# Two-layer trunk with gated mixing, retention, feed-forward blocks and final norm

A Trainium2 kernel in Tile, and a series of changes to it. Each change is traced through the code, then its result is given.

The kernel runs 512 tokens of width 1024 through a gated mixing layer and a retention layer, each followed by a feed-forward block. For most of its matrix products the fp32 operands are split into `F32R` high and low parts, and `mm3` issues three matmuls per product into PSUM banks of the tags `acc` and `mis`. Weights arrive as `Raw` loads, are split into `wH` and `wL` pieces by `prep` and `lower` a few pieces ahead, and feed a list of steps; `seven` replaces eight block products by seven. Activations, values, scores and gates live in tiles of the tag `big`, which has 17 slots of 8 KiB. Generators in `pending` defer evacuation work to the `advance()` of later steps, and the scheduler derives semaphores and slot releases from each tile's reads and writes.

## The inputs

The reference program's inputs, by name, type and shape:

~~~text
x: float32 [1, 512, 1024]
norm_mix_g: float32 [2, 1024]
norm_ffn_g: float32 [2, 1024]
a_w_in: float32 [1, 1024, 4096]
a_b_in: float32 [1, 4096]
a_v_norm_g: float32 [1, 2048]
a_w_s: float32 [1, 8, 128, 128]
a_b_s: float32 [1, 8, 128]
a_w_out: float32 [1, 2048, 1024]
b_w_in: float32 [1, 1024, 6144]
b_head_norm_g: float32 [1, 2048]
b_w_out: float32 [1, 2048, 1024]
mlp_w1: float32 [2, 1024, 4096]
mlp_w2: float32 [2, 4096, 1024]
final_norm_g: float32 [1024]
~~~

## The kernel

This version passes the check below. Parts that the changes do not touch are left out, as marked.

~~~python
from contextlib import ExitStack
import numpy as np
import concourse.bass as bass
import concourse.tile as tile
from concourse import mybir
from concourse.masks import make_identity
from concourse._compat import with_exitstack
F32 = mybir.dt.float32
F32R = mybir.dt.float32r
I32 = mybir.dt.int32
AF = mybir.ActivationFunctionType
ALU = mybir.AluOpType
PSUM = bass.MemoryType.PSUM
P = 128
T = 512
D = 1024
KD = D // P
NT = T // P
FF = 4096
GW = 2048
H = 4
DK = 256
DV = 512
EPS = 1e-6
class Raw:
    def __init__(self, src, parts=1, adds=(), over=None):
        self.src, self.parts, self.tile, self.done = src, parts, None, 0
        self.adds, self.over, self.next, self.slot, self.split, self.uses = adds, over, None, None, 0, 0
        if over is not None:
            over.next = self
    def free(self):
        return self.split >= self.uses and (self.next is None or self.next.free())
class Piece:
    def __init__(self, raw, view, shape, raws=(), make=None, over=None):
        self.raws, self.view, self.shape = [raw, *raws], view, shape
        self.make, self.over = make, over
        self.src = self.hi = self.lo = None
def pieces_f(w, rows, cols):
    out = []
    for c in range(cols[0], cols[1], 256):
        raw = Raw(w[rows[0] : rows[1], c : c + 256].rearrange("(k p) n -> p k n", p=P))
        for i in range(2):
            out.append(Piece(raw, (slice(None), slice(None), slice(i * P, (i + 1) * P)), [P, 8, P]))
    return out
def pieces_t(w, rows, cols, parts=1):
    out = []
    for r in range(rows[0], rows[1], 512):
        raw = Raw(w[r : r + 512, cols[0] : cols[1]].rearrange("(k p) n -> p k n", p=P), parts)
        for i in range(2):
            out.append(Piece(raw, (slice(None), slice(2 * i, 2 * i + 2), slice(None)), [P, 2, 512]))
    return out
def pieces_o(w, rows, cols):
    out = []
    for c in range(cols[0], cols[1], 512):
        raw = Raw(w[rows[0] : rows[1], c : c + 512].rearrange("(k p) n -> p k n", p=P))
        for i in range(2):
            out.append(Piece(raw, (slice(None), slice(None), slice(i * 256, (i + 1) * 256)), [P, 4, 256]))
    return out
@with_exitstack
def trunk(ctx, tc, x, norm_mix_g, norm_ffn_g, a_w_in, a_b_in, a_v_norm_g, a_w_s, a_b_s, a_w_out,
# ... lines 61 to 63 left out
    keep = ctx.enter_context(tc.tile_pool(name="keep", bufs=1))
    wts = ctx.enter_context(tc.tile_pool(name="wts", bufs=3))
    bigp = ctx.enter_context(tc.tile_pool(name="bigp", bufs=17))
    work = ctx.enter_context(tc.tile_pool(name="work", bufs=2))
    psum = ctx.enter_context(tc.tile_pool(name="psum", bufs=6, space=PSUM))
    LOOK = 3
    extra = []
    def big(shape, dt, name):
        return bigp.tile(shape, dt, tag="big", name=name)
    def tmp(name, tag, bufs=2):
        return work.tile([P, T], F32, tag=tag, name=name, bufs=bufs)
    def zt(name):
        return tmp(name, "z", 4)
    def acc(name):
        return psum.tile([P, 512], F32, tag="acc", name=name, bufs=6)
    def mis(name):
        return psum.tile([P, 512], F32, tag="mis", name=name, bufs=2)
    def f32(ap):
        return ap.bitcast(F32)
    ident = keep.tile([P, P], F32, name="ident")
    onesr = keep.tile([P, P], F32R, name="onesr")
    rows = keep.tile([P, P], F32, name="rows")
    rows2 = keep.tile([16, P], F32, name="rows2")
    gT = keep.tile([P, 80], F32, name="gT")
    wide = keep.tile([P, D], F32, name="wide")
    rbc, r2bc = wide[:, 0:T], wide[:, T:D]
    r4 = keep.tile([P, NT], F32, name="r4")
    rh4 = keep.tile([P, NT], F32, name="rh4")
    ssqv = keep.tile([P, NT, 4], F32, name="ssqv")
    rs4 = keep.tile([P, NT], F32, name="rs4")
    ssf = keep.tile([P, NT, 2], F32, name="ssf")
    ms0 = keep.tile([P, NT], F32, name="ms0")
    mhalf = keep.tile([P, NT], F32, name="mhalf")
    keep.tile([P, 336], F32, name="fill")
# ... lines 98 to 113 left out
    MIX, FFN, VG, HG, BU = 0, 16, 32, 48, 64
    order, steps, raws, pending = [], [], [], []
    pos = {"raw": 0, "piece": 0, "low": 0, "done": 0}
    def load_part(r):
        s = r.src.shape[1] // r.parts
        i = r.done
        nc.sync.dma_start(out=r.tile[:, i * s : (i + 1) * s, :], in_=r.src[:, i * s : (i + 1) * s, :])
        r.done += 1
    def place(r):
# ... lines 123 to 126 left out
        if used.count("own") < 2:
            r.slot = "own"
            return wts.tile(shape, F32, tag="raw", name=name, bufs=2)
# ... lines 130 to 151 left out
    def prep_tiles(i):
        p = order[i]
        p.hi = wts.tile(p.shape, F32R, tag="wH", name=f"wH{i}", bufs=4)
        p.lo = wts.tile(p.shape, F32R, tag="wL", name=f"wL{i}", bufs=3)
    def prep(upto, low=None):
        low = upto if low is None else low
        while pos["piece"] < min(upto, len(order)):
            p = order[pos["piece"]]
            if p.over is not None:
                lower(order.index(p.over) + 1)
            while any(raws.index(r) >= pos["raw"] for r in p.raws):
                load_raws()
                if any(raws.index(r) >= pos["raw"] for r in p.raws):
                    lower(pos["low"] + 1)
            prep_tiles(pos["piece"])
            p.src = p.make() if p.make else p.raws[0].tile[p.view]
            nc.scalar.copy(out=p.hi, in_=p.src)
            pos["piece"] += 1
        lower(low)
    def lower(low):
        while pos["low"] < min(low, len(order)):
            p = order[pos["low"]]
            nc.vector.tensor_sub(out=p.lo, in0=p.src, in1=f32(p.hi))
            for r in p.raws:
                r.split += 1
            pos["low"] += 1
            load_raws()
    def launch(g):
        if next(g, "end") != "end":
            pending.append(g)
    def advance():
        for g in list(pending):
            if next(g, "end") == "end":
                pending.remove(g)
    def flush():
        while pending:
            advance()
    def refill():
        n = pos["done"]
        prep(n + (LOOK if n >= 4 else 1), n + (LOOK - 1 if n >= 4 else 1))
    def step(fn, *ps):
        for p in ps:
            order.append(p)
            raws.extend(r for r in p.raws if r not in raws)
            for r in p.raws:
                r.uses += 1
        steps.append((fn, ps))
    def do(fn):
        step(lambda: fn())
    def mm3(ps, ah, al, bh, bl, start, stop, resumed=False):
        for i, (a, b) in enumerate(((ah, bh), (ah, bl), (al, bh))):
            nc.tensor.matmul(ps, lhsT=a, rhs=b, start=start and i == 0, stop=stop and i == 2, skip_group_check=resumed)
    state = {}
    def norm_chunk(k, gcol):
        norm_split(k, gcol)
        squares(k, gcol)
    def fresh_h(k):
        if k % 4 == 0:
            for h, n in ((hH, "hH"), (hL, "hL")):
                t = big([P, 4, T], F32R, f"{n}{k}")
                h[k : k + 4] = [t[:, i, :] for i in range(4)]
    def norm_split(k, gcol):
        fresh_h(k)
        g = gT[:, gcol + k : gcol + k + 1]
        nc.vector.tensor_scalar_mul(hH[k], xT[k], g)
        nc.vector.scalar_tensor_tensor(out=hL[k], in0=xT[k], scalar=g, in1=f32(hH[k]), op0=ALU.mult, op1=ALU.subtract)
    def squares(k, gcol):
        if k == 0:
            state["ssq"] = tmp(f"ssq{gcol}", "ssq", 1)
            nc.scalar.activation(state["ssq"], xT[k], AF.Square)
        else:
            sq = tmp(f"sq{gcol}_{k}", "sq")
            nc.scalar.activation(sq, xT[k], AF.Square)
            nc.gpsimd.tensor_tensor(out=state["ssq"], in0=state["ssq"], in1=sq, op=ALU.add)
    def rsqrt(dst, a, n):
        nc.gpsimd.tensor_tensor(out=dst, in0=a, in1=mhalf[:, 0:n], op=ALU.pow)
    def over_tokens(v):
        return v.unsqueeze(2).broadcast_to([P, NT, P])
    def by_token(v):
        return v.rearrange("p (n j) -> p n j", j=P)
    diag_mask = ident.unsqueeze(1).broadcast_to([P, NT, P])
    def split(src, name, low=nc.vector):
        tag = "uz" if src.shape[1] == T else "small"
        hi, lo = [work.tile(list(src.shape), F32R, tag=tag, name=f"{name}_{i}", bufs=2) for i in range(2)]
        nc.scalar.copy(out=hi, in_=src)
        low.tensor_tensor(out=lo, in0=src, in1=f32(hi), op=ALU.subtract)
        return hi, lo
    def stats(ssq, dst, scale, name):
        hi, lo = split(ssq, f"st_{name}", nc.gpsimd)
        yield
        ps = mis(f"st_{name}")
        nc.tensor.matmul(ps, lhsT=onesr, rhs=hi, start=True, stop=False)
        nc.tensor.matmul(ps, lhsT=onesr, rhs=lo, start=False, stop=True)
        own = tmp(f"own_{name}", "uz")
        a = work.tile([P, NT], F32, tag="ms", name=f"ms_{name}", bufs=2)
        nc.vector.tensor_tensor(out=by_token(own), in0=by_token(ps), in1=diag_mask, op=ALU.mult)
        nc.vector.tensor_reduce(out=a, in_=by_token(own), op=ALU.add, axis=mybir.AxisListType.X)
        nc.vector.tensor_scalar(out=a, in0=a, scalar1=scale, scalar2=EPS, op0=ALU.mult, op1=ALU.add)
        rsqrt(dst, a, NT)
        yield
    def spread(src, dst, name):
        d = []
        for part in split(src, f"sp_{name}"):
            dg = work.tile([P, T], F32R, tag="uz", name=f"dg{len(d)}_{name}", bufs=2)
            nc.vector.tensor_tensor(out=by_token(dg), in0=diag_mask, in1=over_tokens(f32(part)), op=ALU.mult)
            d.append(dg)
        yield
        ps = mis(f"bc_{name}")
        nc.tensor.matmul(ps, lhsT=onesr, rhs=d[0], start=True, stop=False)
        nc.tensor.matmul(ps, lhsT=onesr, rhs=d[1], start=False, stop=True)
        nc.scalar.copy(out=dst, in_=ps)
    def norm(name, wide=True, square=False):
        yield from stats(state["ssq"], r4, 1.0 / D, name)
        if wide:
            yield from spread(r4, rbc, name)
            if square:
                nc.scalar.activation(r2bc, rbc, AF.Square)
    def mm_f(p, ps, bH, bL, ks, last):
        for k in ks:
            mm3(ps, p.hi[:, k, :], p.lo[:, k, :], bH[k], bL[k], k == 0, k == last)
    def mm_o(p, t, ps, bH, bL):
        ts = slice(t * P, (t + 1) * P)
        for k in range(4):
            mm3(ps, p.hi[:, k, ts], p.lo[:, k, ts], bH[:, k, :], bL[:, k, :], k == 0, k == 3)
    def feat(p, bufs, evac, name, behind=None, bank=acc):
        def run(p):
            ps = bank(name)
            mm_f(p, ps, *bufs(), range(8), 7)
            advance()
            refill()
            if behind:
                behind()
            launch(evac(ps))
        step(run, p)
    def feat_late(p, q, bufs, evacs, name, cut, behind=None):
        def run(p, q):
            pa, pb = acc(f"{name}a"), acc(f"{name}b")
            flush()
            for ks in (range(cut), range(cut, 8)):
                for r, ps in ((p, pa), (q, pb)):
                    mm_f(r, ps, *bufs(), ks, 7)
            advance()
            refill()
            if behind:
                behind()
            launch(evacs[0](pa))
            launch(evacs[1](pb))
        step(run, p, q)
    def tokens(plist, bufs, evac, name, behind=None, last=None, banks=(acc,) * 4):
        accs = {}
        behind = behind or {}
        def one(i):
            def run(p):
                if i == 0:
                    for n in range(NT):
                        accs[n] = banks[n](f"{name}_{n}")
                aH, aL = bufs()
                for n in range(NT):
                    s = slice(n * P, (n + 1) * P)
                    for k in range(2):
                        kk = 2 * i + k
                        mm3(accs[n], aH[kk][:, s], aL[kk][:, s], p.hi[:, k, :], p.lo[:, k, :], kk == 0, kk == 7)
                advance()
                refill()
                if i in behind:
                    behind[i]()
                if i == 3:
                    for n in range(NT):
                        launch(evac(n, accs[n]))
            return run
        for i, p in enumerate(plist[:2] if last else plist):
            step(one(i), p)
        if last:
            step(lambda *ps: last(bufs, accs, evac, *ps), *plist[2:])
    def hs():
        return hH, hL
    win = a_w_in[0]
# ... lines 329 to 331 left out
    def load_x(b, h=None):
        s = slice(0, 256) if h is None else slice(h * P, (h + 1) * P)
        nc.sync.dma_start(out=xr2[b // 2][:, b % 2, :, s], in_=xb[:, :, b * 256 + s.start : b * 256 + s.stop])
    def load_a():
        bx["v"] = big([P, GW], F32, "bvb")
        nc.sync.dma_start(out=bx["v"], in_=a_b_in[0, GW : 2 * GW].partition_broadcast(P))
        bx["ws"] = big([P, 2, 8, P], F32, "ws")
        nc.sync.dma_start(out=bx["ws"][:, 0], in_=a_w_s[0].rearrange("g t s -> t g s"))
    def columns(src, lo, hi):
        n = hi - lo
        ps = mis(f"g_t{lo}")
        nc.tensor.transpose(ps[:, 0:n], src[0:n, :], ident[0:n, 0:n])
        nc.vector.tensor_copy(gT[:, lo:hi], ps[:, 0:n])
    def x_chunk(k, first=None):
        ps = (mis, acc)[k // 2 % 2](f"xt{k}")
        for n in range(NT):
# ... lines 348 to 369 left out
    def evac_v(j):
        def ev(n, ps):
            if n == 0:
                v_raw[j] = big([P, NT, 512], F32, f"v{j}")
            z, v = zt(f"vz{j}_{n}"), v_raw[j][:, n, :]
            nc.vector.scalar_tensor_tensor(out=z, in0=ps, scalar=r4[:, n : n + 1], in1=bx["v"][:, j * 512 : (j + 1) * 512], op0=ALU.mult, op1=ALU.add)
            nc.scalar.activation(v, z, AF.Gelu_apprx_tanh)
            nc.scalar.activation(z, v, AF.Square, accum_out=ssqv[:, n, j : j + 1])
            return iter(())
        return ev
    def v_stats():
        s = work.tile([P, NT], F32, tag="ms", name="ssv", bufs=2)
        a = work.tile([P, NT], F32, tag="ms2", name="msv", bufs=1)
        nc.vector.tensor_reduce(out=s, in_=ssqv, op=ALU.add, axis=mybir.AxisListType.X)
        nc.vector.tensor_scalar(out=a, in0=s, scalar1=1.0 / GW, scalar2=EPS, op0=ALU.mult, op1=ALU.add)
        rsqrt(rs4, a, NT)
        v_scale(0)
    def v_scale(j):
        for n in range(NT):
            v = v_raw[j][:, n, :]
            nc.scalar.activation(v, v, AF.Copy, scale=rs4[:, n : n + 1])
    def evac_u(f):
        def ev(ps):
            j, c = f // 4, f % 4
            if c == 0:
                gu[j] = big([P, 4, T], F32, f"gu{j}")
            z = zt(f"uz{f}")
            nc.vector.tensor_mul(z, ps, rbc)
            nc.scalar.activation(gu[j][:, c, :], z, AF.Gelu_apprx_tanh, bias=gT[:, BU + f : BU + f + 1])
            return iter(())
        return ev
    def gate(f):
# ... lines 402 to 423 left out
        launch(gen())
    def evac_x(gcol=None, scaled=False):
        def ev(i, ps):
            if scaled:
                t = tmp(f"xs{i}", "uz")
                nc.vector.tensor_mul(t, ps, r2bc)
                nc.vector.tensor_add(xT[i], xT[i], t)
            else:
                nc.vector.tensor_add(xT[i], xT[i], ps)
            if gcol is not None:
                norm_chunk(i, gcol)
        return ev
    def out_piece(p, i, h, name, gcol=None, between=None, behind=None, act=None, bank=acc, scaled=False):
        ev = evac_x(gcol, scaled)
        hi, lo = act or (yH, yL)
        def run(p):
            for t in range(2):
                ps = bank(f"{name}{h}_{i}{t}")
                mm_o(p, t, ps, hi[h], lo[h])
                if t == 1:
                    advance()
                    refill()
                    if behind:
                        behind()
                elif between:
                    between()
                ev(2 * i + t, ps)
        step(run, p)
    def nxt(g, times=1):
        return lambda: [next(g, None) for _ in range(times)]
    nrm = norm("mix0")
    vl = [pieces_t(win, (0, D), (GW + 512 * j, GW + 512 * (j + 1)), parts=4 if j == 0 else 1) for j in range(4)]
    accs0 = {}
    def two_chunks(i):
        prep(i + 2)
        for k in (2 * i + 2, 2 * i + 3):
            x_chunk(k)
        for k in (2 * i, 2 * i + 1):
            squares(k, MIX)
    def first_chunk(k):
        p = order[0]
        x_chunk(k, [lambda: nc.scalar.copy(out=p.hi[:, k, :], in_=p.raws[0].tile[:, k, :]),
                    lambda: nc.vector.tensor_sub(out=p.lo[:, k, :], in0=p.raws[0].tile[:, k, :], in1=f32(p.hi[:, k, :]))])
    def v0(i):
        def run(p):
            if i == 0:
                for n in range(NT):
                    accs0[n] = acc(f"v0_{n}")
            if i in (1, 2):
                two_chunks(i)
            for k in range(2):
                kk = 2 * i + k
                if i == 0 and k == 1:
                    two_chunks(0)
                if i == 3:
                    prep(5 + k)
                    if k == 0:
                        squares(6, MIX)
                        squares(7, MIX)
                    else:
                        next(nrm)
                wh, wl = p.hi[:, k, :], p.lo[:, k, :]
                for j, (h, w) in enumerate(((hH, wh), (hH, wl), (hL, wh))):
                    if kk == 0 and j == 1:
                        first_chunk(1)
                    for n in range(NT):
                        nc.tensor.matmul(accs0[n], lhsT=h[kk][:, n * P : (n + 1) * P], rhs=w, start=kk == 0 and j == 0, stop=kk == 7 and j == 2)
                if i == 2 and k == 0:
                    columns(rows, 16, 80)
            if i == 3:
                next(nrm)
                for n in range(NT):
                    launch(evac_v(0)(n, accs0[n]))
                next(nrm)
        return run
    for i, p in enumerate(vl[0]):
        step(v0(i), p)
    tokens(vl[1], hs, evac_v(1), "v1", banks=(acc, acc, mis, mis))
    tokens(vl[2], hs, evac_v(2), "v2", {0: nxt(nrm), 1: ws_prep})
    tokens(vl[3], hs, evac_v(3), "v3")
    ul = [pieces_f(win, (0, D), (512 * j, 512 * (j + 1))) for j in range(4)]
    ol = [pieces_o(a_w_out[0], (512 * j, 512 * (j + 1)), (0, D)) for j in range(4)]
    def U(j, i, f=None):
        feat(ul[j][i], hs, evac_u(4 * j + i), f"u{j}_{i}", (lambda: gate(f)) if f is not None else None)
    def O(j, i, f=None):
        out_piece(ol[j][i], i, j, "o", FFN if j == 3 else None, behind=(lambda: gate(f)) if f is not None else None)
    do(advance)
    U(0, 0)
# ... lines 512 to 559 left out
    def split_a(l, i):
        b = 6 + i // 4
        if i % 4 == 0:
            aH[b] = big([P, 4, T], F32R, f"aH{l}_{i}")
            aL[b] = big([P, 4, T], F32R, f"aL{l}_{i}")
        h, lo, a = aH[b][:, i % 4, :], aL[b][:, i % 4, :], aF[b][:, i % 4, :]
        nc.scalar.copy(out=h, in_=a)
        nc.vector.tensor_sub(out=lo, in0=a, in1=f32(h))
    def last_acts():
        return tuple([d[j][:, c, :] for j in (6, 7) for c in range(4)] for d in (aH, aL))
    def seven(w, row, col, a, dst, name, plan=range(7), behind={}):
        def part(i, j):
            r, c = row + 512 * i, col + 512 * j
            return w[r : r + 512, c : c + 512].rearrange("(k p) n -> p k n", p=P)
        t1 = Raw(part(0, 0), adds=[part(0, 1)])
        t2 = Raw(part(1, 1), adds=[part(1, 1)], over=t1)
        t4 = Raw(part(1, 0), adds=[part(1, 0)], over=t2)
        wraws = [Raw(part(0, 0)), t1, Raw(part(1, 0)), t2, Raw(part(1, 1)), Raw(part(0, 1), adds=[part(1, 1)]), t4]
        pl = [[Piece(r, (slice(None), slice(2 * i, 2 * i + 2), slice(None)), [P, 2, 512]) for i in range(2)] for r in wraws]
        parts, banks = {}, {}
        BANK = "acbacaa"
        FIRST = (0, 1, 2)
        OUT = [((0, 0), ALU.add), ((1, 1), ALU.add), ((0, 0), ALU.add), ((0, 1), ALU.subtract), ((0, 1), ALU.add), ((1, 1), ALU.subtract), ((1, 0), ALU.add)]
        def one(s, i):
            then = dict(zip(plan, plan[1:])).get(s)
            def run(p):
                bk = BANK[s]
                if i == 0 and s in FIRST:
                    banks[bk] = [acc(f"sm{name}{bk}{t}") for t in range(2)]
                for t in range(2):
                    for k in range(2):
                        kk = 2 * i + k
                        mm3(banks[bk][t], *parts[s](kk, t), p.hi[:, k, :], p.lo[:, k, :], s in FIRST and kk == 0, kk == 3, True)
                advance()
                refill()
                if i == 0 and then is not None:
                    parts[then] = a(then)
                if (s, i) in behind:
                    behind[s, i]()
                if i == 1:
                    (m, n), op = OUT[s]
                    for t in range(2):
                        v = dst[n][:, 2 * m + t, :]
                        if (n, m) in fresh:
                            nc.scalar.activation(v, banks[bk][t], AF.Copy, scale=1.0 if op == ALU.add else -1.0)
                        else:
                            nc.vector.tensor_tensor(out=v, in0=v, in1=banks[bk][t], op=op)
                    fresh.discard((n, m))
            return run
        def begin():
            parts[plan[0]] = a(plan[0])
        return t1, begin, [lambda s=s: [step(one(s, i), pl[s][i]) for i in range(2)] for s in plan]
    lo_t, hi_t = slice(0, T // 2), slice(T // 2, T)
    def half(v):
        return v.rearrange("p (k t) -> p k t", t=T // 2)
    def side_split(sp):
        return lambda k, t: tuple(sp[:, j, k, t * P : (t + 1) * P] for j in range(2))
    def side_acts(b, name):
        sums = {}
        def block(h, ts, c):
            return aF[b + h][:, 2 * c : 2 * c + 2, ts]
        def src(s, c):
            if s in (0, 2, 6):
                return block(*((0, lo_t), None, (1, lo_t), None, None, None, (1, hi_t))[s], c)
            if s == 1:
                sums["s", c] = half(tmp(f"sa{name}{c}", "uz"))
                nc.vector.tensor_sub(out=sums["s", c], in0=block(0, hi_t, c), in1=block(1, hi_t, c))
            elif s == 3:
                nc.vector.tensor_sub(out=sums["s", c], in0=sums["s", c], in1=block(0, lo_t, c))
            elif s == 4:
                nc.vector.tensor_add(out=sums["s", c], in0=sums["s", c], in1=block(1, lo_t, c))
            else:
                sums["d", c] = half(tmp(f"sd{name}{c}", "sq"))
                nc.vector.tensor_sub(out=sums["d", c], in0=block(0, lo_t, c), in1=block(0, hi_t, c))
                return sums["d", c]
            return sums["s", c]
        def make(s):
            sp = big([P, 2, 4, T // 2], F32R, f"sp{name}{s}")
            for c in range(2):
                v = src(s, c)
                hi, lo = sp[:, 0, 2 * c : 2 * c + 2, :], sp[:, 1, 2 * c : 2 * c + 2, :]
                nc.scalar.copy(out=hi, in_=v)
                nc.vector.tensor_sub(out=lo, in0=v, in1=f32(hi))
            return side_split(sp)
        return make
    def side_h(gcol, name):
        sums = {}
        def g(k):
            return gT[:, gcol + k : gcol + k + 1]
        def scaled(c, k0, ts):
            t = half(sums["all"][:, 2 + c, :])
            for i in range(2):
                k = k0 + 2 * c + i
                nc.scalar.activation(t[:, i, :], xT[k][:, ts], AF.Copy, scale=g(k))
            return t
        def combine(out, c, k0, ts, t):
            for i in range(2):
                k = k0 + 2 * c + i
                nc.vector.scalar_tensor_tensor(out=out[:, i, :], in0=xT[k][:, ts], scalar=g(k), in1=t[:, i, :], op0=ALU.mult, op1=ALU.subtract)
        def make(s):
            if s in (0, 2, 6):
                k0, t0 = ((0, 0), None, (4, 0), None, None, None, (4, 2))[s]
                return lambda k, t: tuple(v[k0 + k][:, (t0 + t) * P : (t0 + t + 1) * P] for v in (hH, hL))
            sp = big([P, 2, 4, T // 2], F32R, f"sp{name}{s}")
            for c in range(2):
                hi, lo = sp[:, 0, 2 * c : 2 * c + 2, :], sp[:, 1, 2 * c : 2 * c + 2, :]
                if s == 1:
                    if c == 0:
                        sums["all"] = big([P, 4, T], F32, f"sa{name}")
                    v = half(sums["all"][:, c, :])
                    combine(v, c, 0, hi_t, scaled(c, 4, hi_t))
                elif s == 5:
                    v = scaled(c, 0, hi_t)
                    combine(v, c, 0, lo_t, v)
                else:
                    v = half(sums["all"][:, c, :])
                    combine(v, c, 0 if s == 3 else 4, lo_t, v)
                if s == 3:
                    nc.scalar.activation(hi, v, AF.Copy, scale=-1.0)
                    nc.vector.scalar_tensor_tensor(out=lo, in0=v, scalar=-1.0, in1=f32(hi), op0=ALU.mult, op1=ALU.subtract)
                else:
                    nc.scalar.copy(out=hi, in_=v)
                    nc.vector.tensor_sub(out=lo, in0=v, in1=f32(hi))
            return side_split(sp)
        return make
    fresh = set()
    def dense(l, hooks):
        pl = pieces_f(mlp_w1[l], (0, D), (0, 1024))
        do(lambda: extra.append(big([P, 2048], F32, f"more{l}")))
        feat_late(pl[0], pl[1], hs, (evac_n(l, 0, 0), evac_n(l, 0, 1)), f"up{l}0", 7)
        for i in range(2, 8):
            feat(pl[i], hs, evac_n(l, 0, i), f"up{l}0_{i}", hooks.get(i))
        for q in range(3):
            pl = pieces_f(mlp_w1[l], (0, D), (1024 * (q + 1), 1024 * (q + 2)))
            _, first, products = seven(mlp_w2[l], 1024 * q, 0, side_acts(2 * q, f"{l}{q}"), tok, f"{l}{q}", (0, 1, 2, 3, 5, 4, 6) if q == 2 else range(7))
            do(first)
            i = j = 0
            for what in "upupupupuupuupp" if q == 2 else "upupupupupupupu":
                if what == "p":
                    products[j]()
                    j += 1
                    if q == 2 and j == 7:
                        do(lambda: [split_a(l, i) for i in range(4, 8)])
                else:
                    feat(pl[i], hs, evac_n(l, q + 1, i), f"up{l}{q + 1}_{i}", bank=mis)
                    i += 1
                    if q == 2 and i == 8:
                        do(lambda: [split_a(l, i) for i in range(4)])
        do(lambda: extra.clear())
    def got_rbc(l, g):
        next(g, None)
        state["rbc", l] = True
    nrm_f0 = norm("ffn0")
    def tok0():
        for c in range(2):
            tok[c] = big([P, NT, 512], F32, f"ytok{c}")
        fresh.update((n, m) for n in range(2) for m in range(2))
    def down_last(gcol, ahead):
        pl = pieces_f(mlp_w2[0], (3072, 4096), (0, D))
        ev = evac_x(gcol)
        def back(i):
            ps = mis(f"yt{i}")
            for n in range(NT):
                nc.tensor.transpose(ps[:, n * P : (n + 1) * P], tok[i // 4][:, n, (i % 4) * P : (i % 4 + 1) * P], ident)
            nc.vector.tensor_add(xT[i], xT[i], ps)
        def evac(i):
            return lambda ps: (ev(i, ps), iter(()))[1]
        feat_late(pl[0], pl[1], last_acts, (evac(0), evac(1)), "dn0", 4, lambda: (back(0), back(1)))
        for i in range(2, 8):
            feat(pl[i], last_acts, evac(i), f"dn0_{i}", lambda i=i: back(i))
            if i in ahead:
                ahead[i]()
    do(tok0)
    dense(0, {2: nxt(nrm_f0), 3: nxt(nrm_f0), 4: nxt(nrm_f0), 5: lambda: got_rbc(0, nrm_f0)})
    do(flush)
    bw = b_w_in[0]
    QW, KW, VW, GWT = 0, H * DK, 2 * H * DK, 2 * H * DK + H * DV
    vF, hooks = {}, {}
    t1, begin_v, vprod = seven(bw, 0, VW, side_h(MIX + 8, "v"), vF, "v", (0, 1, 2, 3, 5, 4, 6), hooks)
    down_last(MIX + 8, {4: lambda: raws.append(t1)})
    nrm1 = norm("mix1")
    tab, qk, vv, pp, oo, gt = {}, {}, {}, {}, {}, {}
    POFF = [0, 512, 896, 1152]
    def load_b():
        tab["t"] = big([P, 4, T], F32, "tab")
        tab["raw"] = [zt(f"trg{i}") for i in range(2)]
        for i in range(2):
            nc.sync.dma_start(out=tab["raw"][i], in_=trig[:, i, :])
        load_decay(0)
    def load_decay(h):
        nc.sync.dma_start(out=tab["t"][:, 2:4, :], in_=decay[:, h : h + 2, :])
    def trig_scaled():
        for i in range(2):
            nc.vector.tensor_mul(tab["t"][:, i, :], tab["raw"][i], rbc)
    def split_v(h, ns):
        if 0 in ns:
            vv[h] = [big([P, NT, DV], F32R, f"vv{n}{h}") for n in "HL"]
        for n in ns:
            hi, lo, v = vv[h][0][:, n, :], vv[h][1][:, n, :], vF[h][:, n, :]
            nc.scalar.activation(hi, v, AF.Copy, scale=r4[:, n : n + 1])
            nc.vector.scalar_tensor_tensor(out=lo, in0=v, scalar=r4[:, n : n + 1], in1=f32(hi), op0=ALU.mult, op1=ALU.subtract)
    def rope(h, which, pa, pb):
        cos, sin = tab["t"][:, 0, :], tab["t"][:, 1, :]
        if which == 0:
            qk[h] = (big([P, 4, T], F32R, f"qkH{h}"), big([P, 4, T], F32R, f"qkL{h}"))
        while "tab" not in state:
            yield
        m = [zt(f"m{h}{which}{i}") for i in range(4)]
        nc.vector.tensor_mul(m[0], pa, cos)
        nc.vector.tensor_mul(m[3], pa, sin)
        nc.vector.tensor_mul(m[1], pb, sin)
        nc.vector.tensor_mul(m[2], pb, cos)
        nc.gpsimd.tensor_tensor(out=m[0], in0=m[0], in1=m[1], op=ALU.subtract)
        nc.gpsimd.tensor_tensor(out=m[2], in0=m[2], in1=m[3], op=ALU.add)
        yield
        for i, mm in ((0, m[0]), (1, m[2])):
            hi, lo = qk[h][0][:, 2 * which + i, :], qk[h][1][:, 2 * which + i, :]
            nc.scalar.copy(out=hi, in_=mm)
            nc.vector.tensor_sub(out=lo, in0=mm, in1=f32(hi))
    def qk_pieces(h, behind, banks=acc):
        out = []
        for which in range(2):
            c0 = (QW, KW)[which] + h * DK
            pl = pieces_f(bw, (0, D), (c0, c0 + DK))
            got = []
            def evac(ps, which=which, got=got):
                got.append(ps)
                return rope(h, which, *got) if len(got) == 2 else iter(())
            for i in range(2):
                n = 2 * which + i
                out.append(lambda p=pl[i], evac=evac, n=n, bank=(acc, banks)[which]: feat(p, hs, evac, f"qk{h}{n}", behind.get(n), bank))
        return out
    def qk_unit(h, behind={}):
        for p in qk_pieces(h, behind):
            p()
    def evac_vv(h):
        def ev(n, ps):
            if n == 0:
                vv[h] = (big([P, NT, DV], F32R, f"vvH{h}"), big([P, NT, DV], F32R, f"vvL{h}"))
            hi, lo = vv[h][0][:, n, :], vv[h][1][:, n, :]
            nc.scalar.activation(hi, ps, AF.Copy, scale=r4[:, n : n + 1])
            nc.vector.scalar_tensor_tensor(out=lo, in0=ps, scalar=r4[:, n : n + 1], in1=f32(hi), op0=ALU.mult, op1=ALU.subtract)
            return iter(())
        return ev
    def scores(h, j):
        if j == 0:
            pp[h] = (big([P, 1280], F32R, f"pH{h}"), big([P, 1280], F32R, f"pL{h}"))
        qh, ql = qk[h]
        n = T - j * P
        ps = mis(f"sc{h}{j}")
        js, iss = slice(j * P, (j + 1) * P), slice(j * P, T)
        for d in range(2):
            mm3(ps[:, :n], qh[:, 2 + d, js], ql[:, 2 + d, js], qh[:, d, iss], ql[:, d, iss], d == 0, d == 1)
        def gen():
            pm = tmp(f"pm{h}{j}", "sq")
            hi, lo = pp[h][0][:, POFF[j] : POFF[j] + n], pp[h][1][:, POFF[j] : POFF[j] + n]
            nc.vector.tensor_mul(pm[:, :n], ps[:, :n], tab["t"][:, 2 + h % 2, :n])
            nc.scalar.copy(out=hi, in_=pm[:, :n])
            yield
            nc.vector.tensor_sub(out=lo, in0=pm[:, :n], in1=f32(hi))
        launch(gen())
    def av(h, c):
        if c == 0:
# ... lines 823 to 830 left out
        def gen():
# ... lines 832 to 840 left out
            if h < 3:
                nc.vector.scalar_tensor_tensor(out=o, in0=ps, scalar=gain, in1=o, op0=ALU.mult, op1=ALU.mult)
                return
            nc.scalar.activation(o, ps, AF.Copy, scale=gain)
            yield
            yield
            nc.vector.tensor_mul(o, o, gt[h][:, c, :])
        launch(gen())
    def head_norm(h):
        yield from stats(state["ssqh"], rh4, 1.0 / DV, f"h{h}")
        yield from spread(rh4, r2bc, f"h{h}")
    def make_y(h, cs):
        if 0 in cs:
            yH[h] = big([P, 4, T], F32R, f"ryH{h}")
            yL[h] = big([P, 4, T], F32R, f"ryL{h}")
        def gen():
            for c in cs:
                nc.vector.tensor_mul(oo[h][:, c, :], oo[h][:, c, :], r2bc)
                nc.scalar.copy(out=yH[h][:, c, :], in_=oo[h][:, c, :])
            for c in cs:
                nc.vector.tensor_sub(out=yL[h][:, c, :], in0=oo[h][:, c, :], in1=f32(yH[h][:, c, :]))
            return
            yield
        launch(gen())
    def evac_g(h, c):
        def ev(ps):
            if c == 0:
                gt[h] = big([P, 4, T], F32, f"gt{h}")
            z = zt(f"gz{h}{c}")
            nc.vector.tensor_mul(z, ps, rbc)
            nc.scalar.activation(gt[h][:, c, :], z, AF.Silu)
            return iter(())
        return ev
    def v_unit(h, behind=None):
        tokens(pieces_t(bw, (0, D), (VW + h * DV, VW + (h + 1) * DV)), hs, evac_vv(h), f"vv{h}", behind)
    def g_unit(h, behind):
        pl = pieces_f(bw, (0, D), (GWT + h * DV, GWT + (h + 1) * DV))
        for i in range(4):
            feat(pl[i], hs, evac_g(h, i), f"g{h}_{i}", behind.get(i))
    def o_unit(h, gcol=None, behind=None):
        behind = behind or {}
        pl = pieces_o(b_w_out[0], (h * DV, (h + 1) * DV), (0, D))
        for i in range(4):
            out_piece(pl[i], i, h, "ro", gcol, between=behind.get((i, 0)), behind=behind.get(i))
    def each(fn, h):
        return {i: (lambda i=i: fn(h, i)) for i in range(4)}
    def finish_head(h):
        g = head_norm(h)
        return {0: nxt(g, 3), (2, 0): nxt(g), 2: lambda: make_y(h, (0, 1)), 3: lambda: make_y(h, (2, 3))}
    def both(*fns):
        return lambda: [f() for f in fns]
    def with_scores(h, of):
        hn, sc = head_norm(of), each(scores, h)
        fin = {0: nxt(hn), 1: nxt(hn, 2), 2: both(nxt(hn), lambda: make_y(of, (0, 1))), 3: lambda: make_y(of, (2, 3))}
        return {i: both(sc[i], fin[i]) for i in range(4)}
    def begin_values():
        extra.append(big([P, 2048], F32, "morev"))
        fresh.update((n, m) for n in range(2) for m in range(2))
        for n in range(2):
            vF[n] = big([P, NT, DV], F32, f"vF{n}")
        load_b()
        begin_v()
    def norm_ready():
        next(nrm1, None)
        trig_scaled()
        state["tab"] = True
    hooks.update({(0, 0): nxt(nrm1), (1, 0): norm_ready})
    do(begin_values)
    turns = qk_pieces(0, {0: nxt(nrm1, 2)}, mis) + qk_pieces(1, {}, mis)
    vprod[0]()
    turns[0]()
    for p, t in zip(vprod[1:], turns[1:]):
        t()
        p()
    turns[7]()
    do(lambda: extra.clear())
    sc = each(scores, 0)
    g_unit(0, {0: sc[0], 1: both(sc[1], lambda: split_v(0, (0, 1))), 2: both(sc[2], lambda: split_v(0, (2, 3))), 3: sc[3]})
    g_unit(1, each(av, 0))
    vs = with_scores(1, 0)
    v_unit(2, {0: vs[0], 1: both(vs[1], lambda: split_v(1, (0, 1))), 2: both(lambda: split_v(1, (2, 3)), vs[2]), 3: vs[3]})
    do(lambda: load_decay(2))
    g_unit(2, each(av, 1))
    o_unit(0, behind=finish_head(1))
    qk_unit(2)
    o_unit(1, behind=each(scores, 2))
    qk_unit(3, each(av, 2))
    v_unit(3, with_scores(3, 2))
    g_unit(3, each(av, 3))
    o_unit(2, behind=finish_head(3))
    o_unit(H - 1, gcol=FFN + 8)
    def to_tokens(c, n):
        if n == 0:
            tok[c] = big([P, NT, 512], F32, f"xtok{c}")
        ps = mis(f"tt{c}{n}")
        for k in range(4):
            nc.tensor.transpose(ps[:, k * P : (k + 1) * P], xT[4 * c + k][:, n * P : (n + 1) * P], ident)
        nc.scalar.copy(out=tok[c][:, n, :], in_=ps)
    nrm_f1 = norm("ffn1")
    def evac_last(c):
        def ev(n, ps):
            xv = tok[c][:, n, :]
            nc.vector.tensor_add(xv, xv, ps)
            nc.scalar.activation(tmp(f"fsq{c}{n}", "sq"), xv, AF.Square, accum_out=ssf[:, n, c : c + 1])
            if c == 0:
                nc.vector.tensor_scalar(out=ms0[:, n : n + 1], in0=ssf[:, n, 0:1], scalar1=1.0 / D, scalar2=EPS, op0=ALU.mult, op1=ALU.add)
                nc.gpsimd.tensor_tensor(out=xv, in0=xv, in1=wide[:, 0:512], op=ALU.mult)
            return iter(())
        return ev
    def finish(n):
        a, y = [work.tile([P, 1], F32, tag=f"f{i}", name=f"f{i}_{n}", bufs=2) for i in "ay"]
        nc.vector.scalar_tensor_tensor(out=a, in0=ssf[:, n, 1:2], scalar=1.0 / D, in1=ms0[:, n : n + 1], op0=ALU.mult, op1=ALU.add)
        rsqrt(y, a, 1)
        o = [zt(f"out{i}{n}") for i in range(2)]
        nc.vector.scalar_tensor_tensor(out=o[1], in0=tok[1][:, n, :], scalar=y, in1=wide[:, 512:D], op0=ALU.mult, op1=ALU.mult)
        nc.sync.dma_start(out=out[0, n * P : (n + 1) * P, 512:1024], in_=o[1])
        nc.scalar.activation(o[0], tok[0][:, n, :], AF.Copy, scale=y)
        nc.scalar.dma_start(out=out[0, n * P : (n + 1) * P, 0:512], in_=o[0])
    def ends(bufs, accs, evac, *ps):
        aH, aL = bufs()
        for n in range(NT):
# ... lines 962 to 970 left out
    def behind_up0(i):
        for a in tt[i]:
            to_tokens(*a)
        if i in norms:
            norms[i]()
    def load_gain():
        nc.sync.dma_start(out=wide, in_=final_norm_g.partition_broadcast(P))
# ... lines 978 to 995 left out
    def warm_up(n):
        warm = mis("warm")
        for _ in range(n):
            nc.tensor.matmul(warm[:, 0:P], lhsT=ident, rhs=ident, start=True, stop=True)
# ... lines 1000 to 1010 left out
_INS = ["x", "norm_mix_g", "norm_ffn_g", "a_w_in", "a_b_in", "a_v_norm_g", "a_w_s", "a_b_s", "a_w_out",
        "b_w_in", "b_head_norm_g", "b_w_out", "mlp_w1", "mlp_w2", "final_norm_g"]
_OUTS = [((1, T, D), "float32")]
# ... lines 1014 to 1025 left out
def kernel(**inputs):
# ... lines 1027 to 1033 left out
    for name, a in given:
        a = np.ascontiguousarray(a)
        arrays[f"in_{name}_dram"] = a
        args.append(nc.dram_tensor(f"in_{name}_dram", a.shape, mybir.dt.from_np(a.dtype), kind="ExternalInput").ap())
    for i, (shape, dtype) in enumerate(_OUTS):
        dt = mybir.dt.from_np(np.dtype(dtype))
        args.append(nc.dram_tensor(f"out_{i}_dram", shape, dt, kind="ExternalOutput").ap())
# ... lines 1041 to 1046 left out
~~~

## The check

Each version is built for the chip and then run in the instruction-level simulator with its race detector on. The run must end, and the outputs must be finite and agree with the reference within bounds. A version can fail by a data race (a PSUM bank conflict among them), a semaphore race, a deadlock, NaN or inf, wrong values, a read of memory that it has not written, or a refusal by the build. The simulator fills memory that was never written with NaN and refuses most reads of bytes that still belong to an earlier tile. Tile gives a tile its slot at its first write; tiles of one tag take their slots in the order in which the code first writes them, while other ready work may be reordered; a deadlock over slots is found when the kernel is built.

## Change 1, to the kernel above

~~~diff
--- before.py
+++ after.py
@@ -273,15 +273,18 @@
         ts = slice(t * P, (t + 1) * P)
         for k in range(4):
             mm3(ps, p.hi[:, k, ts], p.lo[:, k, ts], bH[:, k, :], bL[:, k, :], k == 0, k == 3)
-    def feat(p, bufs, evac, name, behind=None, bank=acc):
+    def feat(p, bufs, evac, name, behind=None, bank=acc, first=False):
         def run(p):
             ps = bank(name)
             mm_f(p, ps, *bufs(), range(8), 7)
             advance()
             refill()
+            if first:
+                launch(evac(ps))
             if behind:
                 behind()
-            launch(evac(ps))
+            if not first:
+                launch(evac(ps))
         step(run, p)
     def feat_late(p, q, bufs, evacs, name, cut, behind=None):
         def run(p, q):
@@ -492,6 +495,7 @@
                     columns(rows, 16, 80)
             if i == 3:
                 next(nrm)
+                prep(7)
                 for n in range(NT):
                     launch(evac_v(0)(n, accs0[n]))
                 next(nrm)
@@ -635,11 +639,13 @@
             return sums["s", c]
         def make(s):
             sp = big([P, 2, 4, T // 2], F32R, f"sp{name}{s}")
+            vs = []
             for c in range(2):
-                v = src(s, c)
-                hi, lo = sp[:, 0, 2 * c : 2 * c + 2, :], sp[:, 1, 2 * c : 2 * c + 2, :]
-                nc.scalar.copy(out=hi, in_=v)
-                nc.vector.tensor_sub(out=lo, in0=v, in1=f32(hi))
+                vs.append(src(s, c))
+                nc.scalar.copy(out=sp[:, 0, 2 * c : 2 * c + 2, :], in_=vs[c])
+            for c in range(2):
+                hi, lo = (sp[:, j, 2 * c : 2 * c + 2, :] for j in range(2))
+                nc.vector.tensor_sub(out=lo, in0=vs[c], in1=f32(hi))
             return side_split(sp)
         return make
     def side_h(gcol, name):
@@ -772,6 +778,8 @@
         nc.gpsimd.tensor_tensor(out=m[0], in0=m[0], in1=m[1], op=ALU.subtract)
         nc.gpsimd.tensor_tensor(out=m[2], in0=m[2], in1=m[3], op=ALU.add)
         yield
+        if h == 0:
+            yield
         for i, mm in ((0, m[0]), (1, m[2])):
             hi, lo = qk[h][0][:, 2 * which + i, :], qk[h][1][:, 2 * which + i, :]
             nc.scalar.copy(out=hi, in_=mm)
@@ -787,7 +795,7 @@
                 return rope(h, which, *got) if len(got) == 2 else iter(())
             for i in range(2):
                 n = 2 * which + i
-                out.append(lambda p=pl[i], evac=evac, n=n, bank=(acc, banks)[which]: feat(p, hs, evac, f"qk{h}{n}", behind.get(n), bank))
+                out.append(lambda p=pl[i], evac=evac, n=n, bank=(acc, banks)[which]: feat(p, hs, evac, f"qk{h}{n}", behind.get(n), bank, h > 0))
         return out
     def qk_unit(h, behind={}):
         for p in qk_pieces(h, behind):
@@ -873,10 +881,12 @@
         return ev
     def v_unit(h, behind=None):
         tokens(pieces_t(bw, (0, D), (VW + h * DV, VW + (h + 1) * DV)), hs, evac_vv(h), f"vv{h}", behind)
+    def g_pieces(h, behind={}, banks=(acc,) * 4):
+        pl = pieces_f(bw, (0, D), (GWT + h * DV, GWT + (h + 1) * DV))
+        return [lambda i=i: feat(pl[i], hs, evac_g(h, i), f"g{h}_{i}", behind.get(i), banks[i]) for i in range(4)]
     def g_unit(h, behind):
-        pl = pieces_f(bw, (0, D), (GWT + h * DV, GWT + (h + 1) * DV))
-        for i in range(4):
-            feat(pl[i], hs, evac_g(h, i), f"g{h}_{i}", behind.get(i))
+        for p in g_pieces(h, behind):
+            p()
     def o_unit(h, gcol=None, behind=None):
         behind = behind or {}
         pl = pieces_o(b_w_out[0], (h * DV, (h + 1) * DV), (0, D))
@@ -906,7 +916,7 @@
         state["tab"] = True
     hooks.update({(0, 0): nxt(nrm1), (1, 0): norm_ready})
     do(begin_values)
-    turns = qk_pieces(0, {0: nxt(nrm1, 2)}, mis) + qk_pieces(1, {}, mis)
+    turns = qk_pieces(0, {0: nxt(nrm1, 2)}, mis) + g_pieces(0, banks=(acc, mis) * 2)
     vprod[0]()
     turns[0]()
     for p, t in zip(vprod[1:], turns[1:]):
@@ -915,7 +925,7 @@
     turns[7]()
     do(lambda: extra.clear())
     sc = each(scores, 0)
-    g_unit(0, {0: sc[0], 1: both(sc[1], lambda: split_v(0, (0, 1))), 2: both(sc[2], lambda: split_v(0, (2, 3))), 3: sc[3]})
+    qk_unit(1, {0: sc[0], 1: both(sc[1], lambda: split_v(0, (0, 1))), 2: both(sc[2], lambda: split_v(0, (2, 3))), 3: sc[3]})
     g_unit(1, each(av, 0))
     vs = with_scores(1, 0)
     v_unit(2, {0: vs[0], 1: both(vs[1], lambda: split_v(1, (0, 1))), 2: both(lambda: split_v(1, (2, 3)), vs[2]), 3: vs[3]})
~~~

This change swaps head 0's gates with head 1's queries and keys, lets `feat` launch its evacuation before `behind`, defers `side_acts` subtractions, adds `prep(7)` and gives head 0's `rope` another yield. Two things are to be checked: whether `vv[0]`, `qk[1]` and `gt[0]` all find `big` slots before `vF[0]` is released, and whether every `wH` and `wL` slot `prep(7)` takes has had its last read.

`evac_g(0, 0)` first writes `gt[0]` during the products. Beside it stand `hH`/`hL` (4), `morev`, `tab`, `vF` (2), `qk[0]` (2), `sums["all"]`, the raw tile of `t1`, at most two `sp` tiles and, allowing for them, two of `xT`: 17 of 17. In `qk_unit(1)` the sums, `sp` and the raw tile of `t1` are read out; `pH0` and `pL0` make 15, and `split_v(0, (0, 1))` adds `vv[0]` for 17.

Piece 2's `advance()` then writes `qk[1]` while `vF[0]` still waits for `split_v(0, (2, 3))`. Its two slots are those of `qk[0]`: `sc[2]` and `sc[3]` read it on the tensor engine, need no new `big` tile, and stand behind matmuls whose weights `refill()` keeps two pieces ahead. The count stays at 17.

`v0(3)` has prepared pieces 4 and 5 before `prep(7)` adds piece 6. Of four `wH` slots, pieces 3, 4 and 5 hold three, and piece 2 was last read in `v0(2)`. Of three `wL` slots, piece 6 takes piece 3's, whose last matmul stands above `prep(7)` in the same step and waits for nothing below it.

Verdict: it passes the check.

Result: the version passed the check.

## Change 2, on top of change 1

~~~diff
--- before.py
+++ after.py
@@ -667,25 +667,29 @@
                 k0, t0 = ((0, 0), None, (4, 0), None, None, None, (4, 2))[s]
                 return lambda k, t: tuple(v[k0 + k][:, (t0 + t) * P : (t0 + t + 1) * P] for v in (hH, hL))
             sp = big([P, 2, 4, T // 2], F32R, f"sp{name}{s}")
+            if s == 1:
+                sums["all"] = big([P, 4, T], F32, f"sa{name}")
+            vs = []
             for c in range(2):
-                hi, lo = sp[:, 0, 2 * c : 2 * c + 2, :], sp[:, 1, 2 * c : 2 * c + 2, :]
-                if s == 1:
-                    if c == 0:
-                        sums["all"] = big([P, 4, T], F32, f"sa{name}")
-                    v = half(sums["all"][:, c, :])
-                    combine(v, c, 0, hi_t, scaled(c, 4, hi_t))
-                elif s == 5:
-                    v = scaled(c, 0, hi_t)
+                if s in (1, 5):
+                    t = scaled(c, *((4, hi_t) if s == 1 else (0, hi_t)))
+                if s == 5:
+                    v = t
                     combine(v, c, 0, lo_t, v)
                 else:
                     v = half(sums["all"][:, c, :])
-                    combine(v, c, 0 if s == 3 else 4, lo_t, v)
+                    if s == 1:
+                        combine(v, c, 0, hi_t, t)
+                    else:
+                        combine(v, c, 0 if s == 3 else 4, lo_t, v)
+                nc.scalar.activation(sp[:, 0, 2 * c : 2 * c + 2, :], v, AF.Copy, scale=-1.0 if s == 3 else 1.0)
+                vs.append(v)
+            for c in range(2):
+                hi, lo = (sp[:, j, 2 * c : 2 * c + 2, :] for j in range(2))
                 if s == 3:
-                    nc.scalar.activation(hi, v, AF.Copy, scale=-1.0)
-                    nc.vector.scalar_tensor_tensor(out=lo, in0=v, scalar=-1.0, in1=f32(hi), op0=ALU.mult, op1=ALU.subtract)
+                    nc.vector.scalar_tensor_tensor(out=lo, in0=vs[c], scalar=-1.0, in1=f32(hi), op0=ALU.mult, op1=ALU.subtract)
                 else:
-                    nc.scalar.copy(out=hi, in_=v)
-                    nc.vector.tensor_sub(out=lo, in0=v, in1=f32(hi))
+                    nc.vector.tensor_sub(out=lo, in0=vs[c], in1=f32(hi))
             return side_split(sp)
         return make
     fresh = set()
@@ -741,7 +745,7 @@
     bw = b_w_in[0]
     QW, KW, VW, GWT = 0, H * DK, 2 * H * DK, 2 * H * DK + H * DV
     vF, hooks = {}, {}
-    t1, begin_v, vprod = seven(bw, 0, VW, side_h(MIX + 8, "v"), vF, "v", (0, 1, 2, 3, 5, 4, 6), hooks)
+    t1, begin_v, vprod = seven(bw, 0, VW, side_h(MIX + 8, "v"), vF, "v", range(7), hooks)
     down_last(MIX + 8, {4: lambda: raws.append(t1)})
     nrm1 = norm("mix1")
     tab, qk, vv, pp, oo, gt = {}, {}, {}, {}, {}, {}
@@ -778,8 +782,6 @@
         nc.gpsimd.tensor_tensor(out=m[0], in0=m[0], in1=m[1], op=ALU.subtract)
         nc.gpsimd.tensor_tensor(out=m[2], in0=m[2], in1=m[3], op=ALU.add)
         yield
-        if h == 0:
-            yield
         for i, mm in ((0, m[0]), (1, m[2])):
             hi, lo = qk[h][0][:, 2 * which + i, :], qk[h][1][:, 2 * which + i, :]
             nc.scalar.copy(out=hi, in_=mm)
@@ -904,7 +906,7 @@
         fin = {0: nxt(hn), 1: nxt(hn, 2), 2: both(nxt(hn), lambda: make_y(of, (0, 1))), 3: lambda: make_y(of, (2, 3))}
         return {i: both(sc[i], fin[i]) for i in range(4)}
     def begin_values():
-        extra.append(big([P, 2048], F32, "morev"))
+        extra.extend(big([P, 2048], F32, f"morev{i}") for i in range(2))
         fresh.update((n, m) for n in range(2) for m in range(2))
         for n in range(2):
             vF[n] = big([P, NT, DV], F32, f"vF{n}")
@@ -925,7 +927,7 @@
     turns[7]()
     do(lambda: extra.clear())
     sc = each(scores, 0)
-    qk_unit(1, {0: sc[0], 1: both(sc[1], lambda: split_v(0, (0, 1))), 2: both(sc[2], lambda: split_v(0, (2, 3))), 3: sc[3]})
+    qk_unit(1, {0: both(sc[0], lambda: split_v(0, range(4))), 1: sc[1], 2: sc[2], 3: sc[3]})
     g_unit(1, each(av, 0))
     vs = with_scores(1, 0)
     v_unit(2, {0: vs[0], 1: both(vs[1], lambda: split_v(1, (0, 1))), 2: both(lambda: split_v(1, (2, 3)), vs[2]), 3: vs[3]})
~~~

This change groups the splits in `side_h`, runs the value products in plain order, reserves a second `morev` tile, removes head 0's extra yield in `rope` and splits `vF[0]` in one call. Two things are to be checked: whether each slice of `sums["all"]` holds the operand its step needs until its last read, and whether `big` has slots for both `morev` tiles alongside the other live tiles.

`make(1)` writes `scaled(c, 4, hi_t)` to slice `2 + c`, and `combine` puts the difference in slice `c`. `make(3)` and `make(4)` then update slice `c` in place, each after the previous `make` has issued its reads of `vs[c]`. `make(5)` writes slice `2 + c`, last read in `make(1)`, and leaves slices 0 and 1 alone. Products 4 and 5 use banks `c` and `a`, so plain order changes neither sum.

During the products `hH`/`hL` take 4 slots, `xT` at most 2, `morev` 2, `tab` 1 and `vF` 2: 11.

`qk_unit(1)` starts from those 11 with `qk[0]` and `gt[0]`: 14. `pH0` and `vv[0]` make 17. The same step finishes `split_v(0, range(4))`, so `vF[0]` leaves before `pL0` is written. `qk[1]` then takes the slots of `qk[0]`, freed by `sc[2]` and `sc[3]` on the tensor engine, which need no new `big` tile: again 17.

Verdict: it passes the check.

Result: the version passed the check.

## Change 3, to the kernel above

~~~diff
--- before.py
+++ after.py
@@ -894,7 +894,7 @@
         fin = {0: nxt(hn), 1: nxt(hn, 2), 2: both(nxt(hn), lambda: make_y(of, (0, 1))), 3: lambda: make_y(of, (2, 3))}
         return {i: both(sc[i], fin[i]) for i in range(4)}
     def begin_values():
-        extra.append(big([P, 2048], F32, "morev"))
+        extra.extend(big([P, 2048], F32, f"morev{i}") for i in range(2))
         fresh.update((n, m) for n in range(2) for m in range(2))
         for n in range(2):
             vF[n] = big([P, NT, DV], F32, f"vF{n}")
~~~

This change makes `begin_values` hold two `morev` tiles in `extra` during the value products, where one was held. Two things are to be checked: whether the 17 `big` slots cover both `morev` tiles together with `vF`, `tab`, `sp`, `sums["all"]`, `qk[0]`, `qk[1]` and the other live tiles until `extra.clear()`, and whether the raw weight loads still find the slots that `place` gives them.

In `g_unit(0)` step 0, `scores(0, 0)` first writes `pH0`, and then `evac_g(0, 0)` writes `gt0`. Live by then are `hH`/`hL` (4), `xT` (eight 2 KiB chunks, so 2), `tab`, `vF` (2), `qk[0]` (2), `qk[1]` (2) and two `morev` tiles: 15, and 17 with `pH0` and `gt0`. Step 1 opens its `advance()` with `nc.vector.tensor_sub(out=lo, in0=pm[:, :n], in1=f32(hi))`, the first write of `pL0`: the eighteenth tile.

`qk[0]` ends with `sc[3]`, behind piece 3's matmuls, which need that piece's `p.lo`. Step 0's `refill()` lowers two pieces on, to piece 2; piece 3 is lowered after step 1's `advance()`, on `nc.vector`, behind `pL0`. `vF[0]` ends in `split_v`, also later there. The `morev` tiles keep prefetched raws until `lower` subtracts them, also on `nc.vector` behind `pL0`. The Trainium skill's "PSUM — Partial Sum Buffer" states that VectorE's queue is strict FIFO. `qk[1]`, `vF[1]`, `xT`, `tab`, `gt0`, `pH0`, `hH` and `hL` have readers in later steps.

The next raw load needs one of the two `raw` slots, and its holder is released by the same `lower`. So it waits as well, and nothing frees a slot for the eighteenth tile.

Verdict: it deadlocks.

Result: the version deadlocked.

~~~text
DeadlockException: Deadlock detected!
Tile raw81_5191 (needed by I-5192, InstDMACopy from kernel.py::120) is waiting for a slot of tag 'raw' of pool 'wts' (bufs=2); all of that tag's slots are held by raw77_4898, raw79_5052.
Tile pL0_5146 (needed by I-5186, InstTensorTensor from kernel.py::819) is waiting for a slot of tag 'big' of pool 'bigp' (bufs=17); all of that tag's slots are held by gt0_5157, hH0_4215, hH4_4347, hL0_4216, hL4_4348, morev0_4481, morev1_4482, pH0_5145, qkH0_4626, qkH1_4957, qkL0_4627, qkL1_4958, tab_4485, vF0_4483, vF1_4484, xT0_86, xT1_87.
If the tiles on a line above must be live at the same time, raise bufs= for their tag or give some of them another tag.
  line 1041, in kernel: with _tile.TileContext(nc) as tc:
~~~
